# A change to a kernel

A Trainium2 kernel in Tile. Each change is traced through the code before it is run; then its result is given, and at the end why.

## The inputs

From the reference program:

~~~python
D_MODEL = 1024
BATCH = 1
SEQ = 512
DEPTH = 2
PLE_DIM = 256
GRID_W = 64
EPS = 1e-6
ROPE_THETA = 10000.0
HA = 4
DH_A = 64
DV_A = 2 * DH_A
WIDTH_A = HA * DV_A
QBLK = 128
CB = 512
CONV_W = 31
HC = 8
DC = 64
WIDTH_C = HC * DC
NA_KR = 8
NA_KC = 16
D_FF = int(math.ceil(8 * D_MODEL / 3 / 256) * 256)
COLS = [
    HA * 2 * DH_A,
    HA * 2 * DH_A,
    WIDTH_A,
    2 * CB,
    WIDTH_C,
    WIDTH_C,
    WIDTH_C,
    3 * D_MODEL,
]
SPLITS = list(np.cumsum(COLS)[:-1].tolist())
D_IN = int(sum(COLS))
kernel_name = "hybrid_diffattn_conformer_natten_block"
_drawn_inputs = setup_inputs
def setup_inputs(seed: int = 0) -> dict:
    key = jax.random.key(seed)
    ks = iter(jax.random.split(key, 32))
    L, D = DEPTH, D_MODEL
    def nrm(shape, scale):
        return jax.random.normal(next(ks), shape, jnp.float32) * scale
    def gain(shape):
        return 1.0 + nrm(shape, 0.02)
    return {
        "x": nrm((BATCH, SEQ, D), 1.0),
        "p": nrm((DEPTH, BATCH, SEQ, PLE_DIM), 1.0),
        "norm_mix": gain((L, D)),
        "w_in": nrm((L, D, D_IN), D ** -0.5),
        "lam_q1": nrm((L, DH_A), 0.1),
        "lam_k1": nrm((L, DH_A), 0.1),
        "lam_q2": nrm((L, DH_A), 0.1),
        "lam_k2": nrm((L, DH_A), 0.1),
        "subln_g": gain((L, DV_A)),
        "conv_w": nrm((L, CONV_W, 1, CB), CONV_W ** -0.5),
        "conv_b": nrm((L, CB), 0.02),
        "cln_g": gain((L, CB)),
        "cln_b": nrm((L, CB), 0.02),
        "rpb": nrm((L, HC, 2 * NA_KR - 1, 2 * NA_KC - 1), 0.02),
        "w_br_a": nrm((L, WIDTH_A, D), WIDTH_A ** -0.5),
        "w_br_b": nrm((L, CB, D), CB ** -0.5),
        "w_br_c": nrm((L, WIDTH_C, D), WIDTH_C ** -0.5),
        "w_o": nrm((L, D, D), D ** -0.5),
        "norm_ffn": gain((L, D)),
        "w_ffn_gate": nrm((L, D, D_FF), D ** -0.5),
        "w_ffn_up": nrm((L, D, D_FF), D ** -0.5),
        "w_ffn_down": nrm((L, D_FF, D), D_FF ** -0.5),
        "norm_ple": gain((L, D)),
        "w_ple_in": nrm((L, PLE_DIM, D), PLE_DIM ** -0.5),
        "w_ple_gate": nrm((L, D, D), D ** -0.5),
        "norm_final": gain((D,)),
    }
def setup_inputs(seed=0):
    import zlib
    import numpy as np
    out = dict(_drawn_inputs(seed))
    spreads = {}
    factors = {'norm_mix': 2.743,
     'subln_g': 5.781,
     'conv_b': 3.297,
     'cln_g': 5.805,
     'cln_b': 6.187,
     'rpb': 8.0,
     'norm_ffn': 3.454,
     'norm_ple': 8.0,
     'norm_final': 2.804}
    for name, (base, spread) in spreads.items():
        noise = np.random.default_rng([zlib.crc32(name.encode()), seed]).standard_normal(out[name].shape)
        drawn = base * np.exp(spread * noise) if base else spread * noise
        out[name] = __import__('jax').numpy.asarray(drawn.astype(out[name].dtype))
    for name, factor in factors.items():
        out[name] = (out[name] * factor).astype(out[name].dtype)
    return out
~~~

## The kernel

This version passes the check below. Parts that the changes do not touch are left out, as marked.

~~~python
import math
import numpy as np
import concourse.bass as bass
import concourse.bacc as bacc
import concourse.tile as tile
from concourse import mybir
from concourse.bass_utils import run_bass_kernel_spmd
from concourse.masks import make_identity
F32 = mybir.dt.float32
F32R = mybir.dt.float32r
I32 = mybir.dt.int32
AF = mybir.ActivationFunctionType
ALU = mybir.AluOpType
AX = mybir.AxisListType
PSUM = bass.MemoryType.PSUM
DRAM = bass.MemoryType.DRAM
P = 128
L = 2
S = 512
GW = 64
GR = 8
D = 1024
KD = 8
HA = 4
HC = 8
CB = 512
CON3W = 31
HALO = CON3W // 2
NA_KR = 8
NA_KC = 16
NW = 256
KEY0 = (0, 64, 192, 256)
PLE = 256
DFF = 2816
NFB = DFF // P
PARTS = (range(0, 8), range(8, 15), range(15, 22))
EPS = 1e-6
OFF_QA, OFF_KA, OFF_VA, OFF_GLU = 0, 512, 1024, 1536
OFF_QC, OFF_KC, OFF_VC, OFF_G = 2560, 3072, 3584, 4096
FILL = -1.0e30
PAR_L = 8 + 8 + 8 + 1 + 4 + 4 + 4 + 4 * CON3W
PAR = L * PAR_L + 8
WARM = 8
BG = dict(glu=2, natten=1, values=3, diff=1, gatec=2, branchc=2, gateb=4, mergea=4, mergea2=2)
FIRST = (["v"] * 4 + ["pt"] * 2 + ["y", "b"], ["y"] * 5 + ["pt"] * 2 + ["b"])
EARLY = 6
QUARTERS = (2, 4, 6)
ORDER = (0, 2, 4, 6, 1, 3, 5, 7)
GAP = 144
BACC = dict(dynamic_dma_scratch_size=1024)
def lam_init(i):
    return 0.8 - 0.6 * math.exp(-0.3 * i)
class Net:
    def __init__(self, nc, tc, a):
        self.nc, self.tc, self.a = nc, tc, a
        self.uid = 0
        self.phase = "pre"
        self.act_set = None
        self.act_now = []
        self.act_prev = []
        self.live = []
# ... lines 62 to 65 left out
        self.chunks = 0
        self.col = self.rb = self.xin = None
    def run(self, gen):
        e = [self.now, gen, self.phase]
        self.live.append(e)
        self.step(e)
        return e
    def step(self, e):
        ph, self.phase = self.phase, e[2]
        try:
            e[0] = self.now + next(e[1])
            e[2] = self.phase
        except StopIteration:
            self.live.remove(e)
        self.phase = ph
    def tick(self):
        self.now += 1
        for e in list(self.live):
            while e in self.live and e[0] <= self.now:
                self.step(e)
        if self.queue and max(self.free, self.queue[0][0]) <= self.now:
            _, gen, ph, gap = self.queue.pop(0)
            self.free = self.now + gap
            old, self.phase = self.phase, ph
            self.run(gen)
            self.phase = old
    def later(self, gen, delay, gap):
        self.queue.append((self.now + delay, gen, self.phase, gap))
    def drain(self, e):
        while e in self.live:
            self.step(e)
    def chunk(self):
        self.chunks += 1
        if self.chunks % 4 == 0:
            self.tick()
    def ready(self, fn):
        if self.rb is not None:
            fn()
        else:
            self.wait.append((self.phase, fn))
    def nm(self, s):
        self.uid += 1
        return f"{self.phase}_{s}_{self.uid}"
    def sb(self, tag, shape, dt=F32, bufs=None):
        return self.pool.tile(shape, dt, name=self.nm(tag), tag=tag, bufs=bufs or self.bufs[tag])
    def parts_of(self, tag, shape, n, dt=F32):
        t = self.sb(tag, [P, n, *shape], dt)
        return [t[:, k] for k in range(n)]
    def ps(self, tag, shape=(P, 512), dt=F32):
        return self.psum.tile(list(shape), dt, name=self.nm(tag), tag=tag, bufs=self.pbufs[tag])
    def act(self, out, in_, func, table=None, **kw):
        i = self.nc.scalar.activation(out, in_, func, **kw)
        if table is not None:
            if table != self.act_set:
                self.act_prev, self.act_now, self.act_set = self.act_now, [], table
            for q in self.act_prev:
                self.tc.add_manual_dep(
                    i.ins, q,
                    mybir.DependencyInfo(mybir.DependencyClass.NoSync, mybir.DependencyReason.DATA),
                    reason="table",
                )
            self.act_now.append(i.ins.name)
        return i
    def tt(self, out, a, b, op):
        return self.nc.vector.tensor_tensor(out, a, b, op)
    def stt(self, out, a, s, b, op0, op1):
        return self.nc.vector.scalar_tensor_tensor(out, a, s, b, op0, op1)
    def split(self, hi, lo, src):
        self.act(hi, src, AF.Copy)
        return self.tt(lo, src, hi.bitcast(F32), ALU.subtract)
    def weights(self, ap, n):
        with self.tc.high_priority(offset=min(self.w_ahead, self.tc.cur_priority - self.p0)):
            raw = self.sb("wr", [P, 1024])
            hi = self.sb("wh", [P, 1024], F32R)
            lo = self.sb("wl", [P, 1024], F32R)
            self.nc.sync.dma_start(raw[:, :n], ap[:, :n])
            self.low = self.split(hi[:, :n], lo[:, :n], raw[:, :n])
        return hi, lo
    def mm3(self, out, wh, wl, ah, al, first, last):
        mm = self.nc.tensor.matmul
        mm(out, wh, ah, start=first, stop=False)
        mm(out, wh, al, start=False, stop=False)
        mm(out, wl, ah, start=False, stop=last)
    def gemm(self, out, ap, acts, first=True, last=True):
        n = len(acts)
        for o in range(0, n, 8):
            c = min(8, n - o)
            wh, wl = self.weights(ap[:, o * P:(o + c) * P], c * P)
            for k in range(c):
                s = slice(k * P, (k + 1) * P)
                h = self.halves(acts[o + k])
                self.mm3(out, wh[:, s], wl[:, s], h[0], h[1],
                         first and o + k == 0, last and o + k == n - 1)
                self.chunk()
    def pair(self, outs, aps, acts):
        n = len(acts)
        ws = [self.weights(ap, n * P) for ap in aps]
        for ks in (range(n - 1), (n - 1,)):
            for out, (wh, wl) in zip(outs, ws):
                for k in ks:
                    s = slice(k * P, (k + 1) * P)
                    self.mm3(out, wh[:, s], wl[:, s], *self.halves(acts[k]), k == 0, k == n - 1)
                    self.chunk()
    def norm(self, sq, n, waits, done, spread=True, eps=None):
        nc = self.nc
        yield waits[0]
        st = self.ps("tr", (P, 4, P))
        for c in range(4):
            nc.tensor.transpose(st[:, c, :], sq[:, c * P:(c + 1) * P], self.ident)
        with self.tc.high_priority(offset=min(200, self.tc.cur_priority - self.p0) if n == D and self.p0 is not None else 0):
            sm = self.sb("sm", [P, 4])
            nc.vector.tensor_reduce(out=sm, in_=st, op=ALU.add, axis=AX.X)
            ms = self.sb("sm", [P, 4])
            if eps is None:
                nc.vector.tensor_scalar(ms, sm, 1.0 / n, EPS, ALU.mult, ALU.add)
            else:
                self.stt(ms, sm, 1.0 / n, eps, ALU.mult, ALU.add)
            col = self.sb("rc", [P, 4])
            nc.gpsimd.tensor_tensor(col, ms, self.power, ALU.pow)
        yield waits[1]
        bc = self.ps("tr", (P, 4, P))
        for c in range(4):
            nc.tensor.transpose(bc[:, c, :], col[:, c:c + 1].to_broadcast([P, P]), self.ident)
        bc = bc.rearrange("p a b -> p (a b)")
        done(col, self.spread(bc) if spread else bc)
    def rows(self, col, rb):
        self.col, self.rb = col, rb
        wait, self.wait = self.wait, []
        for ph, fn in wait:
            old, self.phase = self.phase, ph
            fn()
            self.phase = old
        if self.xin:
            self.renorm = self.run(self.scaled(self.xin))
            self.xin = None
    def scaled(self, xs):
        for k, x in enumerate(xs):
            yield 1
            self.tt(x, x, self.rb, ALU.mult)
            self.hs.append(self.operand(x, self.par(self.i, "mix", k), "h"))
    def main_norm(self, sq, waits=(2, 2), x=None):
        self.col = self.rb = None
        self.xin, self.hs = x, []
        self.run(self.norm(sq, D, waits, self.rows))
    def spread(self, bc):
        r = self.sb("rb", [P, 512])
        self.act(r, bc, AF.Copy)
        return r
    def operand(self, x, g, h):
        if h == "b":
            h = self.sb(h, [P, 512], F32R), self.sb(h, [P, 512], F32R)
        elif isinstance(h, str):
            h = self.sb(h, [P, 2, 512], F32R)
        hi, lo = self.halves(h)
        self.act(hi, x, AF.Copy, scale=g)
        self.low_x = self.stt(lo, x, g, hi.bitcast(F32), ALU.mult, ALU.subtract)
        return h
    def halves(self, h):
        return h if isinstance(h, tuple) else (h[:, 0, :], h[:, 1, :])
    def norm_chunk(self, k, x, g, tag, st):
        if k == KD - 1:
            self.sumsq(k, x, st)
        h = self.operand(x, g, tag)
        if k < KD - 1:
            self.sumsq(k, x, st)
        return h
    def sumsq(self, k, x, st):
        if k == 0:
            st.append(self.sb("ss", [P, 512]))
            self.act(st[0], x, AF.Square)
        else:
            q = self.sb("t", [P, 512])
            self.act(q, x, AF.Square)
            self.tt(st[0], st[0], q, ALU.add)
    def build(self):
        nc, tc, a = self.nc, self.tc, self.a
        self.bufs = dict(wr=3, wh=3, wl=3, h=8, qk=2, kh=2, v=4, pt=2, y=5, z=5, x=4, t=7, rp=4,
                         e=4, a=3, r=2, rb=1, ss=1, sm=8, rc=4, b=2, s=8)
        self.bg, self.w_ahead = BG, 400
        self.pbufs = dict(mm=3, sc=2, tr=2, av=1)
        with tc.tile_pool(name="sb", bufs=1) as self.pool, \
                tc.tile_pool(name="ps", bufs=1, space=PSUM) as self.psum, \
                tc.tile_pool(name="dr", bufs=1, space=DRAM) as dram:
            xs = dram.tile([KD, P, 512], F32, name="xs")
            self.pis = dram.tile([KD, P, 512], F32, name="pis")
            with tc.manual_schedule(engines={mybir.EngineType.PE}):
                h = self.opening()
# ... lines 253 to 256 left out
    def opening(self):
        nc, a = self.nc, self.a
        self.p0 = None
        self.parts = self.sb("par", [P, PAR], bufs=1)
        self.small()
        xc = [t for _ in range(KD // 2) for t in self.parts_of("x", [512], 2)]
        raws = [self.sb(tag, [P, 512]) for tag in ("rp", "e") for _ in range(4)]
        head = self.sb("a", [P, KD + P])
        nc.sync.dma_start(head, a["head"])
# ... lines 266 to 269 left out
        for _ in range(WARM):
            nc.tensor.matmul(warm, self.zero_r, self.zero_r[:, None, :].to_broadcast([P, 4, P]),
                             start=True, stop=True)
        his = [t[:, o:o + 512] for t in [self.sb("y", [P, 1024], F32R) for _ in range(4)]
               for o in (0, 512)]
# ... lines 275 to 277 left out
        h, st = [], []
        self.i, self.phase = 0, "glu"
        for k in range(KD):
# ... lines 281 to 283 left out
            if k == 3:
                nc.sync.dma_start(self.parts, a["par"])
            hi, lo = his[k], los[k]
            if k == 0:
# ... lines 288 to 294 left out
            if k == 0:
                self.opening_products(hi, lo, ah, al)
            for m, ps in enumerate(self.first if k else ()):
                s = slice(m * P, m * P + P)
                self.mm3(ps, hi[:, s], lo[:, s], ah, al, False, k == KD - 1)
            if k:
                self.sumsq(k - 1, xc[k - 1], st)
            if k == KD - 1:
                self.sumsq(k, xc[k], st)
# ... lines 304 to 307 left out
    def opening_products(self, hi, lo, ah, al):
        mm = self.nc.tensor.matmul
        cols = [slice(m * P, m * P + P) for m in range(len(self.first))]
        for m, ps in enumerate(self.first):
            mm(ps, hi[:, cols[m]], ah, start=True, stop=False)
            if m == 0:
                mm(ps, lo[:, cols[m]], ah, start=False, stop=False)
        for m, ps in enumerate(self.first):
            mm(ps, hi[:, cols[m]], al, start=False, stop=False)
        for m, ps in enumerate(self.first[1:], 1):
            mm(ps, lo[:, cols[m]], ah, start=False, stop=False)
    def small(self):
        for tag in ("ident", "ones"):
            self.sb(tag, [P, P], bufs=1)
        for tag in ("onesr", "zeror"):
            self.sb(tag, [P, P], F32R, bufs=1)
        for tag, n in (("b", 2 * NW), ("s", 10), ("sm", 8), ("rc", 4)):
            self.sb(tag, [P, n])
        for tag, n in (("lam", 2 * L), ("nlam", L), ("subg", L), ("power", 4)):
            self.sb(tag, [P, n], bufs=1)
        self.sb("gap", [P, GAP], bufs=1)
    def par(self, i, name, k=0):
        off = {"mix": 0, "ffn": 8, "ple": 16, "sub": 24, "cb": 25, "lg": 29, "lb": 33, "cw": 37}
        c = L * PAR_L + k if name == "fin" else i * PAR_L + off[name] + k
        return self.parts[:, c:c + 1]
    def consts(self):
        nc, a = self.nc, self.a
        self.zero_r = self.sb("zeror", [P, P], F32R, bufs=1)
        nc.vector.memset(self.zero_r.bitcast(F32), 0.0)
        self.ident = self.sb("ident", [P, P], bufs=1)
        make_identity(nc, self.ident)
        self.power = self.sb("power", [P, 4], bufs=1)
        nc.vector.memset(self.power, -0.5)
        self.ones = self.sb("ones", [P, P], bufs=1)
        nc.vector.memset(self.ones, 1.0)
        self.act(self.sb("rc", [P, 1]), self.ones[:, 0:1], AF.Sigmoid, table="sigmoid")
        self.ones_r = self.sb("onesr", [P, P], F32R, bufs=1)
        nc.vector.tensor_copy(self.ones_r, self.ones)
    def lambdas(self):
# ... lines 347 to 350 left out
        self.tt(pr, lv[:, 0, :].rearrange("p (a b) -> p a b", b=64),
                lv[:, 1, :].rearrange("p (a b) -> p a b", b=64), ALU.mult)
        ls = self.sb("lam", [P, 2 * L], bufs=1)
        nc.vector.tensor_reduce(out=ls, in_=pr, op=ALU.add, axis=AX.X)
        self.act(ls, ls, AF.Exp, table="exp")
        self.nlam = self.sb("nlam", [P, L], bufs=1)
        self.tt(self.nlam, ls[:, 0:L], ls[:, L:2 * L], ALU.subtract)
        self.subg = self.sb("subg", [P, L], bufs=1)
        for i in range(L):
            v = self.nlam[:, i:i + 1]
            nc.vector.tensor_scalar(v, v, lam_init(i), -1.0, ALU.add, ALU.mult)
            nc.vector.tensor_scalar(self.subg[:, i:i + 1], self.par(i, "sub"),
                                    1.0 - lam_init(i), None, ALU.mult)
    def layer(self, i, h, xsrc, xs):
        self.i, self.h = i, h
        zs, cs = [], []
        self.todo = self.taps(zs, cs)
        self.glu(zs)
        if i == 0:
            self.lambdas()
        yc, ya, yb = [], [], []
        sn, sd = {}, {}
        self.natten_in(0, sn, yc)
        self.drain(self.renorm)
        self.h = self.hs
        self.natten_v(sn)
        last = self.glu_last(zs)
        self.natten_in(1, sn, yc)
        next(last)
        self.natten_in(2, sn, yc)
        next(last)
        self.natten_in(3, sn, yc)
        acc, gb = [], []
        self.diff_in(0, sd, ya)
        self.diff_v(0, sd)
        self.diff_in(1, sd, ya)
        self.gate_c(acc, 0)
        self.diff_in(2, sd, ya)
        self.diff_v(1, sd)
        self.diff_in(3, sd, ya)
        for m in range(1, KD):
            self.gate_c(acc, m)
        for m in range(2):
            self.gate_b(gb, m, AF.Copy, None)
        for g in acc + gb:
            self.act(g, g, AF.Sigmoid, table="sigmoid")
        self.branch_c(acc, yc)
        for m in range(2, 4):
            self.gate_b(gb, m, AF.Sigmoid, "sigmoid")
        self.merge_a(ya, acc)
        conv = self.run(self.conv(cs, yb))
        pairs = self.inputs()
        for m in range(4, KD):
            self.gate_b(gb, m, AF.Sigmoid, "sigmoid")
            for n in ((0, 1), (2,), (3,), ())[m - 4]:
                self.input_block(pairs, n)
        self.drain(conv)
        mg = self.merge_b(yb, acc, gb)
        ws = self.pair_weights(4)
# ... lines 410 to 413 left out
    def proj(self, col0, tag="mm"):
        if self.first:
            return self.first.pop(0)
        ps = self.ps(tag)
        self.gemm(ps, self.a["w_in"][self.i, col0 // P], self.h)
        return ps
    def glu(self, zs):
        self.phase = "glu"
        if not self.first:
            self.first = [self.ps("mm") for _ in range(2)]
            self.pair(self.first, [self.a["w_in"][self.i, (OFF_GLU + o) // P] for o in (CB, 0)], self.h)
        nc = self.nc
        for j in range(3):
            sg, ta = self.sb("t", [P, 512]), self.sb("t", [P, 512])
            z = self.sb("z", [P, GW + 2 * HALO, GR])
            zs.append(z)
            pg = self.proj(OFF_GLU + CB + j * P, "sc" if self.i == 0 and j == 2 else "mm")
            def gate(pg=pg, sg=sg):
                self.tt(sg, pg, self.rb, ALU.mult)
                self.act(sg, sg, AF.Sigmoid, table="sigmoid")
            self.ready(gate)
            pa = self.proj(OFF_GLU + j * P)
            def value(j=j, pa=pa, sg=sg, ta=ta, z=z):
                self.tt(ta, pa, self.rb, ALU.mult)
                zc = self.gated(z, ta, sg)
                if j:
                    self.background(zc, self.bg["glu"])
            self.ready(value)
    def gated(self, z, a, g):
        nc = self.nc
        zc = self.tt(z[:, HALO:HALO + GW, :].rearrange("p a b -> p (a b)"), a, g, ALU.mult)
        nc.vector.memset(z[:, 0:HALO, 0:1], 0.0)
        nc.vector.memset(z[:, HALO + GW:, GR - 1:GR], 0.0)
        nc.vector.tensor_copy(z[:, 0:HALO, 1:GR], z[:, GW:GW + HALO, 0:GR - 1])
        nc.vector.tensor_copy(z[:, HALO + GW:, 0:GR - 1], z[:, HALO:2 * HALO, 1:GR])
        return zc
    def glu_last(self, zs):
        self.phase = "glu"
        sg = self.sb("t", [P, 512])
        z = self.sb("z", [P, GW + 2 * HALO, GR])
        self.act(sg, self.proj(OFF_GLU + CB + 3 * P), AF.Sigmoid, table="sigmoid")
        yield
        self.phase = "glu"
        self.gated(z, self.proj(OFF_GLU + 3 * P), sg)
        zs.append(z)
        yield
    def taps(self, zs, cs):
        for j, z in enumerate(zs):
            zf = z.rearrange("p a b -> p (a b)")
            c = self.sb("z", [P, 512])
            cs.append(c)
            for d in range(CON3W):
                w = self.par(self.i, "cw", j * CON3W + d)
                src = zf[:, d * GR:d * GR + 512]
                if d == 0:
                    yield self.nc.vector.tensor_scalar(c, src, w, self.par(self.i, "cb", j),
                                                       ALU.mult, ALU.add)
                else:
                    yield self.stt(c, src, w, c, ALU.mult, ALU.add)
    def background(self, after, n):
        ph, self.phase = self.phase, "conv"
        for _ in range(n):
            i = next(self.todo, None)
            if i is not None:
                self.tc.add_manual_dep(
                    i.ins, after.ins.name,
                    mybir.DependencyInfo(mybir.DependencyClass.NoSync, mybir.DependencyReason.DATA),
                    reason="background")
        self.phase = ph
    def conv(self, cs, ys):
        self.phase = "conv"
        nc, i = self.nc, self.i
        for _ in self.todo:
            pass
        sm = self.sb("ss", [P, 512])
        self.tt(sm, cs[0], cs[1], ALU.add)
        self.tt(sm, sm, cs[2], ALU.add)
        self.tt(sm, sm, cs[3], ALU.add)
        hi, lo = (self.sb("rp", [P, 512], F32R) for _ in range(2))
        self.split(hi, lo, sm)
        yield 2
        mu = self.ps("tr")
        nc.tensor.matmul(mu, self.ones_r, hi, start=True, stop=False)
        nc.tensor.matmul(mu, self.ones_r, lo, start=False, stop=True)
        st = []
        for j, c in enumerate(cs):
            self.stt(c, mu, -1.0 / CB, c, ALU.mult, ALU.add)
            self.sumsq(j, c, st)
        def done(col, rb):
            for j, c in enumerate(cs):
                self.tt(c, c, rb, ALU.mult)
                sg = self.sb("t", [P, 512])
                self.act(sg, c, AF.Sigmoid, table="sigmoid",
                         scale=self.par(i, "lg", j), bias=self.par(i, "lb", j))
                self.nc.vector.tensor_scalar(c, c, self.par(i, "lg", j), self.par(i, "lb", j),
                                             ALU.mult, ALU.add)
                if j % 2 == 0:
                    two = self.parts_of("qk", [2, 512], 2, F32R)
                y = two[j % 2]
                self.tt(c, c, sg, ALU.mult)
                self.split(y[:, 0, :], y[:, 1, :], c)
                ys.append(y)
        yield from self.norm(st[0], CB, (3, 1), done)
    def values(self, ap, parts):
        mm = self.nc.tensor.matmul
        accs = [self.ps("mm", (P, 2, 256)) for _ in range(2)]
        for o in range(0, KD, 4):
            wh, wl = self.weights(ap[:, o * 256:(o + 4) * 256], 1024)
            both = [(k, t) for k in range(o, o + 4) for t in range(4)]
            if o == 0:
                both.sort(key=lambda kt: kt[1] // 2)
            for n, (k, t) in enumerate(both):
                s = slice((k - o) * 256, (k - o + 1) * 256)
                out = accs[t // 2][:, t % 2, :]
                ts = slice(t * P, (t + 1) * P)
                mm(out, self.h[k][:, 0, ts], wh[:, s], start=k == 0 and t % 2 == 0,
                   stop=False, skip_group_check=True)
                mm(out, self.h[k][:, 0, ts], wl[:, s], start=False, stop=False,
                   skip_group_check=True)
                mm(out, self.h[k][:, 1, ts], wh[:, s], start=False,
                   stop=k == KD - 1 and t % 2 == 1, skip_group_check=True)
                if n % 2:
                    self.chunk()
        vs = []
        for acc in accs:
            v = self.sb("v", [P, 2, 512], F32R)
            for t in range(2):
                for hi, lo, a in parts(v[:, t], acc[:, t]):
                    self.split(hi, lo, a)
            vs.append(v)
        return vs
    def natten_in(self, pr, st, ys):
        self.phase = "natten"
        st4 = self.sb("qk", [P, 4, 512], F32R)
        k2 = self.sb("x", [P, 2, 512], F32R)
        for s, off in enumerate((OFF_QC, OFF_KC)):
            ps = self.proj(off + pr * P)
            f = 1.0 if s else 0.125
            nat, low = self.sb("kh", [P, 512], F32R), self.sb("t", [P, 512], F32R)
            if pr == 0:
                t = low.bitcast(F32)
                self.stt(t, ps, f, self.rb, ALU.mult, ALU.mult)
                ps, f = t, 1.0
            self.act(nat, ps, AF.Copy, scale=f)
            self.background(self.stt(low, ps, f, nat.bitcast(F32), ALU.mult, ALU.subtract),
                            self.bg["natten"])
            self.stack(nat, low, st4[:, 2 * s:2 * s + 2], k2 if s else None)
        ys.append(self.sb("y", [P, 2, 512], F32R))
        for n in range(4):
            self.later(self.natten_unit(pr, n // 2, n % 2, st4, k2, st, ys[pr]), 6 if pr == 3 else 5 if pr else 10, 1)
    def stack(self, nat, low, one, two):
        for n, part in enumerate((nat, low)):
            for st, r in ((one, 64 * n), (two, 64 - 64 * n)):
                for u in range(2):
                    if st is not None:
                        self.nc.sync.dma_start(st[r:r + 64, u].bitcast(F32),
                                               part[64 * u:64 * u + 64].bitcast(F32))
    def natten_v(self, st):
        self.phase = "natten"
        mm = self.nc.tensor.matmul
        accs = [self.ps(t) for t in ("mm", "mm", "av", "sc")]
        for o in range(0, KD, 2):
            wh, wl = self.weights(self.a["w_vc"][self.i][:, o * 512:(o + 2) * 512], 1024)
            self.background(self.low, self.bg["values"])
            for k in (o, o + 1):
                s = slice((k - o) * 512, (k - o + 1) * 512)
                for t, out in enumerate(accs):
                    hi, lo = (a[:, t * P:(t + 1) * P] for a in self.halves(self.h[k]))
                    mm(out, hi, wh[:, s], start=k == 0, stop=False)
# ... lines 583 to 659 left out
    def gate_c(self, acc, m):
        self.phase = "gatec"
        ps = self.proj(OFF_G + 2 * D + m * P)
        if m % 2 == 0:
            acc += self.parts_of("x", [512], 2)
        self.background(self.act(acc[m], ps, AF.Copy), self.bg["gatec"])
    def branch_c(self, acc, ys):
        self.phase = "branchc"
        for m in range(KD):
            ps = self.ps("mm")
            self.gemm(ps, self.a["w_br_c"][self.i, m], ys)
            self.background(self.tt(acc[m], acc[m], ps, ALU.mult), self.bg["branchc"])
    def merge_a(self, ys, acc):
        self.phase = "mergea"
        for m in range(KD):
            ps = self.proj(OFF_G + m * P)
            g = self.sb("t", [P, 512])
            self.background(self.act(g, ps, AF.Sigmoid, table="sigmoid"), self.bg["mergea"])
            pb = self.ps("mm")
            self.gemm(pb, self.a["w_br_a"][self.i, m], ys)
            self.tt(g, g, pb, ALU.mult)
            self.background(self.tt(acc[m], acc[m], g, ALU.add), self.bg["mergea2"])
    def gate_b(self, gs, m, func, table):
        self.phase = "gateb"
        ps = self.proj(OFF_G + D + m * P)
        if m % 2 == 0:
            gs += self.parts_of("v", [512], 2)
        self.background(self.act(gs[m], ps, func, table=table), self.bg["gateb"])
    def merge_b(self, ys, acc, gs):
        self.phase = "mergeb"
        out = []
        for m in range(KD):
            pb = self.ps("mm")
            self.gemm(pb, self.a["w_br_b"][self.i, m], ys)
            self.tt(gs[m], gs[m], pb, ALU.mult)
            self.tt(acc[m], acc[m], gs[m], ALU.add)
            mg = self.sb("y" if m < 5 else "v", [P, 2, 512], F32R)
            self.split(mg[:, 0, :], mg[:, 1, :], acc[m])
            out.append(mg)
        return out
    def scores(self, out, st4, k2, u, qs, ks):
        for n, st in enumerate((st4[:, 2 + u], k2[:, u])):
            self.nc.tensor.matmul(out, st4[:, u, qs], st[:, ks], start=n == 0, stop=n == 1)
    def diff_in(self, head, st, ys):
        self.phase = "diff"
        if head == 0:
            st["tabs"] = []
            for t in range(2):
                c = self.sb("r", [P, 512])
                self.nc.sync.dma_start(c, self.a["rope"][t])
                st["tabs"].append(c)
        st4 = self.sb("qk", [P, 4, 512], F32R)
        k2 = self.sb("x", [P, 2, 512], F32R)
        for s, off in enumerate((OFF_QA, OFF_KA)):
            ps = self.proj(off + head * P)
            raw, rot = self.sb("rp", [P, 512]), self.sb("rp", [P, 512])
            self.act(raw, ps, AF.Copy, scale=1.0 if s else 0.125)
            for b in range(4):
                o = b ^ 1
                self.nc.sync.dma_start(rot[32 * b:32 * b + 32], raw[32 * o:32 * o + 32])
            self.background(self.tt(raw, raw, st["tabs"][0], ALU.mult), self.bg["diff"])
            self.tt(rot, rot, st["tabs"][1], ALU.mult)
            self.tt(raw, raw, rot, ALU.add)
            nat, low = self.sb("kh", [P, 512], F32R), raw.bitcast(F32R)
            self.split(nat, low, raw)
            self.stack(nat, low, st4[:, 2 * s:2 * s + 2], k2 if s else None)
        box = dict(s0=self.sb("sm", [P, 4]))
        for qt in range(4):
            self.later(self.diff_unit(head, qt, st4, k2, st, box, ys), 6 if head else 7, 2)
    def diff_v(self, g, st):
        self.phase = "diff"
        st["v", g] = self.values(self.a["w_va"][self.i, g], lambda v, a: ((v[:, 0:256], v[:, 256:512], a),))
    def diff_unit(self, head, qt, st4, k2, st, box, ys):
# ... lines 733 to 735 left out
        if t == 0:
            return
        yield 3
        ats = [box[2 * half], box[2 * half + 1]]
        pps = []
        for kp in range(2):
# ... lines 742 to 747 left out
            pp = self.sb("pt", [P, 2, 2, 256], F32R)
            self.split(pp[:, 0], pp[:, 1], pt)
            pps.append(pp)
        yield 2
        if half == 0:
            box["av"] = self.ps("av")
        av = box["av"]
        cs = slice((head % 2) * P, (head % 2) * P + P)
        for kp in range(2):
            for u in range(2):
                v = st["v", head // 2][kp][:, u].rearrange("p (a b) -> p a b", a=2)
                self.mm3(av[:, half * 256:half * 256 + 256], v[:, 0, cs], v[:, 1, cs],
                         pps[kp][:, 0, u], pps[kp][:, 1, u], kp * 2 + u == 0, kp * 2 + u == 3)
        if half == 0:
            return
        eps = self.sb("sm", [P, 4])
        self.stt(eps, box["s0"], EPS, box["s0"], ALU.mult, ALU.mult)
        o = self.sb("t", [P, 512])
        sq = self.sb("ss", [P, 512])
        self.act(sq, av, AF.Square)
        self.act(o, av, AF.Copy, scale=self.subg[:, i:i + 1])
        def done(col, bc):
            self.tt(o, o, bc, ALU.mult)
            y = self.sb("y", [P, 2, 512], F32R)
            self.split(y[:, 0, :], y[:, 1, :], o)
            ys.append(y)
        yield from self.norm(sq, P, (1, 2), done, spread=False, eps=eps)
    def probs(self, st4, k2, qt, s0):
        nc, i = self.nc, self.i
        qs = slice(qt * P, (qt + 1) * P)
        m = self.sb("s", [P, 10])
        es = []
        for u in range(2):
            sc = self.ps("sc")
            self.scores(sc, st4, k2, u, qs, slice(0, 512))
            nc.vector.tensor_reduce(out=m[:, u:u + 1], in_=sc, op=ALU.max, axis=AX.X, negate=True)
            e = self.sb("e" if u else "a", [P, 512])
            self.act(e, sc, AF.Exp, table="exp", bias=m[:, u:u + 1],
                     accum_out=m[:, 3:4] if u else s0[:, qt:qt + 1])
            es.append(e)
# ... lines 788 to 792 left out
    def w_o(self, mg, xsrc):
        self.phase = "wo"
        xs, h, st, self.four = [], [], [], []
        self.zs = [self.parts_of("z", [2, 256], 2, F32R) for _ in range(4)]
        for m in range(KD):
            if m % 2 == 0:
# ... lines 799 to 809 left out
            self.tt(xo, xo, ps, ALU.add)
            h.append(self.norm_chunk(m, xo, self.par(self.i, "ffn", m), "h", st))
            xs.append(xo)
            if m == 4:
# ... lines 814 to 819 left out
    def quarters(self, x, h, j):
        one, two = slice(0, 256), slice(256, 512)
        g = lambda k: self.par(self.i, "ffn", k)
        f = []
        for k in (2 * j, 2 * j + 1):
            v = self.sb("t", [P, 512])
            self.act(v, x[k], AF.Copy, scale=g(k))
            f.append(v)
        b11, b12, b21, b22 = f[0][:, one], f[0][:, two], f[1][:, one], f[1][:, two]
# ... lines 829 to 836 left out
            d = [self.sb("rp", [P, 2, 256], F32R) for _ in range(2)]
# ... lines 838 to 847 left out
    def seven(self, wg, wu, bs, tags, spare, md, first, fb):
        nc = self.nc
        with self.tc.high_priority(offset=min(self.w_ahead, self.tc.cur_priority - self.p0)):
            lo, up = slice(0, 512), slice(512, 1024)
            g, a22 = self.sb("wr", [P, 1024]), self.sb("r", [P, 512])
# ... lines 853 to 861 left out
            ws = {}
            def halve(hi, lo, src, names):
                i = self.split(hi, lo, src)
                for q, name in enumerate(names):
                    c = slice(q * 512, q * 512 + 512)
                    ws[name] = (hi[:, c], lo[:, c])
                return i
            wide = lambda: (self.sb("wh", [P, 1024], F32R), self.sb("wl", [P, 1024], F32R))
# ... lines 870 to 880 left out
        A, C, Q = (self.ps(t, (P, 2, 256)) for t in tags)
        def product(out, w, b, first):
            wh, wl = ws[w]
            mm = nc.tensor.matmul
            for k in range(4):
                c = slice(k * P, k * P + P)
                bh, bl = bs[k][b]
                mm(out, wh[:, c], bh, start=first and k == 0, stop=False, skip_group_check=True)
                mm(out, wh[:, c], bl, start=False, stop=False, skip_group_check=True)
                mm(out, wl[:, c], bh, start=False, stop=k == 3, skip_group_check=True)
            self.chunk2()
# ... lines 892 to 915 left out
        rb = self.rb.rearrange("p (a b) -> p a b", a=2)
# ... lines 917 to 923 left out
        def rest(then):
            i = self.act(gg, gg, AF.Silu, table="silu")
            if then is not None:
                self.behind(i, then)
            self.tt(gg, gg, uu, ALU.mult)
            self.held = self.split(*self.halves(md), gg.rearrange("p a b -> p (a b)"))
        self.pending.append(rest)
    def behind(self, i, then):
        self.tc.add_manual_dep(
            i.ins, then.ins.name,
            mybir.DependencyInfo(mybir.DependencyClass.NoSync, mybir.DependencyReason.DATA),
            reason="order",
        )
    def flush(self, then=None):
        while self.pending:
            self.pending.pop(0)(then)
    def chunk2(self):
        self.halfs += 1
        if self.halfs % 2 == 0:
            self.tick()
    def ffn(self, h, x):
        self.phase = "ffn"
        i = self.i
        self.halfs, self.pending = 0, []
        st, hn, bs = [], [], self.four
# ... lines 949 to 980 left out
    def inputs(self):
        self.phase = "pin"
        pairs = []
        for k in range(2):
            r = self.sb("t", [P, 512])
            self.nc.sync.dma_start(r, self.a["pT"][self.i, k])
            hi, lo = self.sb("e", [P, 512], F32R), self.sb("e", [P, 512], F32R)
            self.split(hi, lo, r)
            pairs.append((hi, lo))
        return pairs
    def input_block(self, pairs, m):
        self.phase = "pin"
        ps = self.ps("sc")
        self.gemm(ps, self.a["w_pi"][self.i, m], pairs)
        o = self.sb("t", [P, 512])
        self.act(o, ps, AF.Copy)
        self.nc.sync.dma_start(self.pis[m], o)
    def pair_weights(self, m):
        self.phase = "pin"
        nc = self.nc
        raw = self.sb("t", [P, 2, 256])
        hi, lo = self.sb("kh", [P, 2, 256], F32R), self.sb("a", [P, 2, 256], F32R)
        with self.tc.high_priority(offset=min(self.w_ahead, self.tc.cur_priority - self.p0)):
            for b in range(2):
                nc.sync.dma_start(raw[:, b], self.a["w_pi"][self.i, m + b])
            self.split(hi, lo, raw)
        return hi, lo
    def input_pair(self, ws, pairs, m):
        self.phase = "pin"
# ... lines 1010 to 1020 left out
    def embedded(self, m):
        t = self.sb("a", [P, 512])
        self.nc.sync.dma_start(t, self.pis[m])
        return t
    def ple(self, h, x, xs, pairs):
        self.phase = "ple"
        nc, i = self.nc, self.i
        last = i == L - 1
        hn, st = [], []
# ... lines 1030 to 1042 left out
            def gate(pg=pg, g=g):
                self.tt(g, pg, self.rb, ALU.mult)
                self.act(g, g, AF.Sigmoid, table="sigmoid")
# ... lines 1046 to 1051 left out
            def rest(m=m, pi=pi, g=g):
                self.tt(g, g, pi, ALU.mult)
                self.tt(x[m], x[m], g, ALU.add)
                if last:
                    hn.append(self.sb("h", [P, 512]))
                    self.act(hn[m], x[m], AF.Copy, scale=self.par(0, "fin", m))
                    self.sumsq(m, x[m], st)
                else:
                    nc.sync.dma_start(xs[m], x[m])
                    hn.append(self.norm_chunk(m, x[m], self.par(i + 1, "mix", m), FIRST[1][m], st))
# ... lines 1062 to 1065 left out
        self.main_norm(st[0], (3, 2), x=x)
        return hn
    def gains(self):
        o = self.ps("tr", (P, 2, P))
        for u in range(2):
            g = self.par(0, "fin", KD - 2 + u)
            self.nc.tensor.transpose(o[:, u], g.to_broadcast([P, P]), self.ident)
        self.gain = self.sb("b", [P, 2 * P])
        self.act(self.gain, o.rearrange("p a b -> p (a b)"), AF.Copy)
    def final(self, h, x, pairs, hn, most):
        nc, i, mm = self.nc, self.i, self.nc.tensor.matmul
        def side_by_side(src, k0, n):
            raw = self.sb("wr", [P, n, 2, P])
            hi, lo = self.sb("wh", [P, n, 2 * P], F32R), self.sb("wl", [P, n, 2 * P], F32R)
            with self.tc.high_priority(offset=self.w_ahead):
                for b in range(2):
                    nc.sync.dma_start(raw[:, :, b], src[KD - 2 + b][:, k0 * P:(k0 + n) * P]
                                      .rearrange("p (a b) -> p a b", b=P))
                self.split(hi, lo, raw.rearrange("p a b c -> p a (b c)"))
            return [(hi[:, k], lo[:, k]) for k in range(n)]
# ... lines 1086 to 1089 left out
        def products(out, ws, acts, t, ks):
            ts = slice(t * P, (t + 1) * P)
            for k in ks:
                hi, lo = self.halves(acts[k])
                a, z = k == 0, k == len(acts) - 1
                mm(out, hi[:, ts], ws[k][0], start=a, stop=False)
                mm(out, hi[:, ts], ws[k][1], start=False, stop=False)
                mm(out, lo[:, ts], ws[k][0], start=False, stop=z)
        def turn(tag, src, t):
            o = self.ps(tag, (P, 4, P))
            for u, a in enumerate(src):
                nc.tensor.transpose(o[:, u], a[:, t * P:(t + 1) * P], self.ident)
            return o.rearrange("p a b -> p (a b)")
# ... lines 1103 to 1113 left out
            ms = self.sb("sm", [P, 1])
# ... lines 1115 to 1134 left out
        def inputs(t):
            pis.append(self.ps("sc", (P, 256)))
            products(pis[t], wi, pairs, t, range(2))
        def chunks(t):
            pair.append(turn("tr", (hn[4], hn[5], x[0], x[1]), t))
# ... lines 1140 to 1156 left out
                part = self.sb("sm", [P, 4])
# ... lines 1158 to 1177 left out
def _halves(w):
    b = _blocks(w).reshape(L, NFB, P, KD, P)
    return np.ascontiguousarray(b[:, :, :, ORDER]).reshape(L, NFB, P, D)
def _blocks(w):
    k, m = w.shape[-2:]
    lead = w.shape[:-2]
    n = len(lead)
    w = w.reshape(*lead, k // P, P, m // P, P)
    w = w.transpose(*range(n), n + 2, n + 1, n, n + 3)
    return np.ascontiguousarray(w).reshape(*lead, m // P, P, (k // P) * P)
def _vblocks(w):
    w = w.reshape(L, KD, P, 2, 256).transpose(0, 3, 2, 1, 4)
    return np.ascontiguousarray(w).reshape(L, 2, P, KD * 256)
def _wide(w):
    w = w.reshape(L, KD, P, 512).transpose(0, 2, 1, 3)
    return np.ascontiguousarray(w).reshape(L, P, KD * 512)
def _cols(v):
    v = v.reshape(-1, v.shape[-1])
    return v.reshape(v.shape[0], -1, P).transpose(2, 0, 1).reshape(P, -1)
def _token_order():
    t = np.arange(S)
    return (t % GR) * GW + t // GR
def _rope_tables():
    inv = np.float32(1.0) / (10000.0 ** (np.arange(0, 64, 2) / 64)).astype(np.float32)
    ang = np.arange(S, dtype=np.float32)[:, None] * inv[None, :]
    ang = np.concatenate([ang, ang], axis=-1)
    cos, sin = np.cos(ang), np.sin(ang)
    sin[:, :32] = -sin[:, :32]
    n = _token_order()
    return np.ascontiguousarray(
        np.stack([np.concatenate([c[n].T, c[n].T], axis=0) for c in (cos, sin)])).astype(np.float32)
# ... lines 1209 to 1211 left out
    cs = np.clip(w - NA_KC // 2, 0, GW - NA_KC)
# ... lines 1213 to 1223 left out
def _first(w):
    c = [OFF_GLU + (0 if m % 2 else CB) + m // 2 * P for m in range(4)]
    w = np.concatenate([w[:, o:o + P] for o in c], axis=1)
    return np.ascontiguousarray(w).reshape(KD, P, 4 * P)
# ... lines 1228 to 1231 left out
    par = []
# ... lines 1233 to 1246 left out
        "bias": _bias_tiles(f["rpb"]),
# ... lines 1248 to 1262 left out
def kernel(**inputs):
    arrays = _layout(inputs)
    nc = bacc.Bacc("TRN2", target_bir_lowering=False, num_devices=1, **BACC)
    a = {n: nc.dram_tensor(n, x.shape, mybir.dt.from_np(x.dtype), kind="ExternalInput").ap()
         for n, x in arrays.items()}
    a["out"] = nc.dram_tensor("out", (S, D), F32, kind="ExternalOutput").ap()
# ... lines 1269 to 1276 left out
~~~

## The check

Each version is built for the chip and then run in the instruction-level simulator with its race detector on. The run must end, and the outputs must be finite and agree with the reference within bounds. A version can fail by a data race, a semaphore race, a deadlock, NaN or inf, wrong values, a read of memory that it has not written, or a refusal by the build. The simulator fills memory that was never written with NaN and refuses most reads of bytes that still belong to an earlier tile. Tile gives a tile its slot at its first write; tiles of one tag take their slots in the order in which the code first writes them, while other ready work may be reordered; a deadlock over slots is found when the kernel is built. The race detector takes semaphore waits and drains, with what follows from them, as order. Queue order serves between TensorE's matmuls and transposes, except in the row-tile case below; on another engine it does not order a compute instruction's write after an earlier compute instruction's read, whatever the distance. It also counts as data races, when nothing orders them, two engines on one PSUM bank and 32-partition quadrant, reads included; two matmuls from different row tiles of one tiling mode into one bank and quadrant; and two Pool instructions in which different Q7 cores both read or both write the same 16 partitions, the cores being counted from each operand's start partition. A wait on an engine's compute instruction covers its earlier compute instructions. Most reads of SBUF or PSUM bytes last written under another tensor's name are refused, padding included.

## Change 1, to the kernel above

~~~diff
--- before.py
+++ after.py
@@ -25,6 +25,7 @@
 HC = 8
 CB = 512
 CON3W = 31
+NEAR = 2
 HALO = CON3W // 2
 NA_KR = 8
 NA_KC = 16
@@ -229,9 +230,9 @@
         if k < KD - 1:
             self.sumsq(k, x, st)
         return h
-    def sumsq(self, k, x, st):
+    def sumsq(self, k, x, st, tag="ss"):
         if k == 0:
-            st.append(self.sb("ss", [P, 512]))
+            st.append(self.sb(tag, [P, 512]))
             self.act(st[0], x, AF.Square)
         else:
             q = self.sb("t", [P, 512])
@@ -381,6 +382,8 @@
         next(last)
         self.natten_in(3, sn, yc)
         acc, gb = [], []
+        self.phase, self.fars = "conv", []
+        self.far = self.run(self.far_taps(zs, self.fars))
         self.diff_in(0, sd, ya)
         self.diff_v(0, sd)
         self.diff_in(1, sd, ya)
@@ -458,8 +461,8 @@
         zs.append(z)
         yield
     def taps(self, zs, cs):
-        for j, z in enumerate(zs):
-            zf = z.rearrange("p a b -> p (a b)")
+        for j in range(NEAR):
+            zf = zs[j].rearrange("p a b -> p (a b)")
             c = self.sb("z", [P, 512])
             cs.append(c)
             for d in range(CON3W):
@@ -470,6 +473,22 @@
                                                        ALU.mult, ALU.add)
                 else:
                     yield self.stt(c, src, w, c, ALU.mult, ALU.add)
+    def far_taps(self, zs, cs):
+        zf = [z.rearrange("p a b -> p (a b)") for z in zs]
+        for tag in ("rb", "ss"):
+            cs.append(self.sb(tag, [P, 512], bufs=1))
+        for d in range(CON3W):
+            for j in range(NEAR, 4):
+                w = self.par(self.i, "cw", j * CON3W + d)
+                src = zf[j][:, d * GR:d * GR + 512]
+                c = cs[j - NEAR]
+                if d == 0:
+                    self.act(c, src, AF.Identity, scale=w, bias=self.par(self.i, "cb", j))
+                else:
+                    p = self.sb("b", [P, 512])
+                    self.act(p, src, AF.Copy, scale=w)
+                    self.nc.gpsimd.dma_start(c, p, accum_op=ALU.add)
+                yield 1
     def background(self, after, n):
         ph, self.phase = self.phase, "conv"
         for _ in range(n):
@@ -485,7 +504,9 @@
         nc, i = self.nc, self.i
         for _ in self.todo:
             pass
-        sm = self.sb("ss", [P, 512])
+        self.drain(self.far)
+        cs = cs + self.fars
+        sm = self.sb("rp", [P, 512])
         self.tt(sm, cs[0], cs[1], ALU.add)
         self.tt(sm, sm, cs[2], ALU.add)
         self.tt(sm, sm, cs[3], ALU.add)
@@ -498,7 +519,7 @@
         st = []
         for j, c in enumerate(cs):
             self.stt(c, mu, -1.0 / CB, c, ALU.mult, ALU.add)
-            self.sumsq(j, c, st)
+            self.sumsq(j, c, st, "rp")
         def done(col, rb):
             for j, c in enumerate(cs):
                 self.tt(c, c, rb, ALU.mult)
@@ -763,7 +784,7 @@
         eps = self.sb("sm", [P, 4])
         self.stt(eps, box["s0"], EPS, box["s0"], ALU.mult, ALU.mult)
         o = self.sb("t", [P, 512])
-        sq = self.sb("ss", [P, 512])
+        sq = self.sb("t", [P, 512])
         self.act(sq, av, AF.Square)
         self.act(o, av, AF.Copy, scale=self.subg[:, i:i + 1])
         def done(col, bc):
~~~

### Trace

1. The diff, hunk by hunk.
 - `NEAR = 2` is a new constant.
 - `sumsq` takes a `tag`, default `"ss"`, for its first tile.
 - `layer` starts `far_taps(zs, self.fars)` after `natten_in(3, ...)`, under phase "conv".
 - `taps` covers j = 0, 1 only, tag "z".
 - `far_taps` is new: accumulators under tags "rb" and "ss" with `bufs=1`, products under tag "b", ACT writes, and accumulating DMAs from the Pool queue.
 - `conv` drains `self.far`, appends `self.fars` to `cs`, and moves `sm` to tag "rp".
 - `conv` calls `sumsq(j, c, st, "rp")`, which moves its `st[0]` from "ss" to "rp".
 - `diff_unit` moves `sq` from "ss" to "t".

2. Does `far_taps` see all four z tiles? `glu` appends three, for j = 0..2. `glu_last` appends the fourth after its second `self.proj`, before its second `yield`, and `layer` calls `next(last)` twice before the new lines. So `zf` has four entries, and `zf[2]` and `zf[3]` exist. The z tile is [P, 64+30, 8], or 752 columns. The last slice, d = 30, is `240:752`, which is in bounds.

3. `taps` is a lazy generator, and `zs[j]` is read when the body advances. The first `next(self.todo)` comes from `value` with j = 1, when zs[0] and zs[1] are already appended, so no index error arises. The "z" tag has 5 slots: zs take four, c0 the fifth, and c1 needs the slot of zs[0], which is released after the 31 taps of c0 that come earlier in code. That closes.

4. Operands of the new ACT writes. `self.act(c, src, AF.Identity, scale=w, bias=self.par(...))` uses [P, 1] columns of `self.parts`; `self.act(p, src, AF.Copy, scale=w)` has the same form as `self.act(hi, x, AF.Copy, scale=g)` in `operand`. The accumulate is issued from gpsimd, and the Trainium skill's DMA page ties per-element accumulate to SWDGE, which is that queue. Both sides are F32 in SBUF, so there is no cast. Nothing illegal shows.

5. Can the accumulates on one c overtake each other? For j = 2: d = 0 writes c on ACT, then d = 1..30 give 30 accumulating DMAs into the same tile. The same page says that two DMAs on one queue are not ordered and that an accumulate must wait for the earlier one's semaphore. Each of these DMAs writes the tile c, and Tile tracks write-after-write on tile accesses and emits the semaphore waits itself. The first one follows the ACT write of c by the same tracking. That question closes on Tile's dependency tracking.

6. Tag "b", 2 slots. `p` is 512 columns and `small` reserved `("b", 2 * NW)`, also 512, so no growth. Each p is read by one DMA and then released: d = 1 takes one slot for j = 2 and one for j = 3, and d = 2 waits for those DMAs. The bias users of "b" lie in `natten_unit`, whose lines are left out, so their interleaving is not judged.

7. Who holds "ss" while `cs[3]` (the far tile for j = 3) occupies it? In the printed lines, the users are `sumsq` with the default tag, `conv` and `diff_unit`. The last two were moved by this diff: `sm` and `st[0]` to "rp", `sq` to "t". In conv, "rp" has 4 slots and holds sm, hi, lo and st[0]; that fits. `diff_unit` adds one "t" tile to a tag of 7. The next default `sumsq` is in the w_o phase, after the convolution has finished with c. No overlap is visible for "ss".

8. Who holds "rb" while `cs[2]` (the far tile for j = 2) occupies it? `bufs` prints `rb=1`, and `far_taps` passes `bufs=1`. Before it, the tag's tile is the main norm's row tile. Its printed readers in this layer up to that point are `gate`, `value`, `natten_in` with pr == 0 and `scaled`, the last finished by `self.drain(self.renorm)`. All of them precede `natten_in(3)`, so the far tile can get the slot. Its first write is the Identity ACT at d = 0.

9. The other writer of "rb" is `spread`: `r = self.sb("rb", [P, 512])`, then `self.act(r, bc, AF.Copy)`. `norm` reaches it through `done(col, self.spread(bc) if spread else bc)` with `spread=True` by default. `conv` ends with `yield from self.norm(st[0], CB, (3, 1), done)` and passes no `spread`, so it does call `spread`. `diff_unit` passes `spread=False`, so it does not. Is the far tile in "rb" finished by the time conv's `spread` writes r?

10. Following conv: `cs = cs + self.fars` makes cs = [z-tile, z-tile, rb-tile, ss-tile]. `sm` reads cs[2]; `self.stt(c, mu, -1.0 / CB, c, ...)` rewrites it; `sumsq` squares it. Then `norm` makes the column and the transposes into `bc`, and `spread` allocates r. After that, `done` runs for j = 0..3: `self.tt(c, c, rb, ALU.mult)`. At j = 0 and 1, c sits in "z" slots. At j = 2, c is the far tile in the single "rb" slot, and the operand `rb` is r, of the same tag. Four more accesses of that c follow: the Sigmoid, `tensor_scalar`, `self.tt(c, c, sg, ALU.mult)` and `split`.

11. Slot accounting for "rb", one slot. Occupant: cs[2]. Its release depends on all its accessors, including the j = 2 multiplication by r. The first write of r, the ACT copy in `spread`, needs the slot and so waits for that release. The multiplication needs r's data. Cycle: r's write → release of cs[2] → `tt(c, c, rb)` → r's write. No reordering helps, because the data dependency runs through r itself.

12. Could a second slot or another name break the cycle? The new code asks for one buffer, `self.bufs["rb"]` is 1 where printed, and the diff alters no entry of that dictionary. Could conv take `rb` from `self.rb` instead? No: `done`'s `rb` is its parameter, which is the return value of `spread`. Could cs[2] be copied elsewhere first? `cs + self.fars` only joins lists. The cycle stands in layer 0 already.

13. Left-out lines of `natten_unit`, `diff_unit` and `layer` are not needed for this finding: `far_taps`, `conv`, `norm`, `spread` and `bufs` are printed whole where it matters.

14. Weighing: the accumulating DMA chain is the conspicuous new access, but Tile's write-after-write tracking orders it. The "ss" tag was cleared of its in-window users, while the "rb" tag was not: conv's own norm needs that one slot while cs[2] still lives there and still has to be multiplied by its content. This holds on every schedule and is met while slots are assigned, before any simulation. The forecast is a deadlock over the "rb" slot, found by the build.

Verdict before the run: it deadlocks (chance of passing: 3 in 100).

### Result

The version deadlocked.

~~~text
DeadlockException: Deadlock detected!
Tile ffn_r_1072_5360 (needed by I-5364, InstDMACopy from kernel.py::880) is waiting for a slot of tag 'r' of pool 'sb' (bufs=2); all of that tag's slots are held by ffn_r_1036_5086, ffn_r_1057_5231.
Tile wo_x_941_4656 (needed by I-4657, InstDMACopy from kernel.py::822) is waiting for a slot of tag 'x' of pool 'sb' (bufs=4); all of that tag's slots are held by gatec_x_442_2154, gatec_x_582_2876, gatec_x_616_3038, gatec_x_646_3185.
Tile conv_rb_877_4353 (needed by I-4354, InstActivation from kernel.py::118) is waiting for a slot of tag 'rb' of pool 'sb' (bufs=1); all of that tag's slots are held by conv_rb_291_1424.
Tile mergeb_wh_911_4527 (needed by I-4530, InstActivation from kernel.py::118) is waiting for a slot of tag 'wh' of pool 'sb' (bufs=3); all of that tag's slots are held by mergeb_wh_896_4455, mergeb_wh_901_4479, mergeb_wh_906_4503.
Tile mergeb_wr_925_4598 (needed by I-4601, InstDMACopy from kernel.py::142) is waiting for a slot of tag 'wr' of pool 'sb' (bufs=3); all of that tag's slots are held by mergeb_wr_910_4526, mergeb_wr_915_4550, mergeb_wr_920_4574.
If the tiles on a line above must be live at the same time, raise bufs= for their tag or give some of them another tag.
  line 1290, in kernel: with tile.TileContext(nc) as tc:
~~~

## Trying a fix

Step 11 found this. `conv_rb_291_1424` is the far tile `cs[2]`; `conv_rb_877_4353`, needed by I-4354, is the row tile of `spread` in conv's norm. The single "rb" slot cannot hold both. Conv's norm must provide its row values without a second "rb" tile.

~~~diff
--- before.py
+++ after.py
@@ -535,5 +535,5 @@
                 self.split(y[:, 0, :], y[:, 1, :], c)
                 ys.append(y)
-        yield from self.norm(st[0], CB, (3, 1), done)
+        yield from self.norm(st[0], CB, (3, 1), done, spread=False)
     def values(self, ap, parts):
         mm = self.nc.tensor.matmul
~~~

With `spread=False`, `done` multiplies each c by the PSUM tile "tr", as `diff_unit` does; only one input is in PSUM. No new "rb" tile is written, so `cs[2]` releases its slot after its last use. The "tr" slot stays held for four Vector multiplications that need only c and bc, which closes no cycle. The other four lines follow from the stalled convolution. Left are faults hidden so far, chiefly the accumulating DMAs in the simulator. Chance of passing: 77 in 100.

The patched version passed the check.

The run confirms that the build finds a slot order and that outputs pass; it was not run on a chip. The patch cures the fault and keeps the whole change. It gives up the early release of one of two "tr" slots, now held through four multiplications instead of one copy. A second "rb" slot, in `bufs` and in `far_taps`, is another place to mend; whether it fits was not tried.

## Why change 1 failed

The deciding rule comes from how Tile gives slots: a tag with one slot cannot hold two tiles when the first must still be read together with the second, because release waits for every accessor. Before the change all four `cs` were "z" tiles, so "rb" was free when conv's norm called `spread`.

On a chip. The build stops while the instructions are being ordered, so no program exists and nothing reaches a chip.

The trace in hindsight. Steps 9 to 11 decided it.

Step 10 miscounts: "Four more accesses of that c follow". Four calls follow, but `split` issues an activation and a subtract that both read c, so five instructions do. The cycle is unaffected.

The result confirms step 8, that the far tile did get the slot. Step 6 left the bias users of "b" open because of left-out lines. Neither 'b' nor 'ss' is among the waiting tags, and the patched version keeps both uses and passes. No second fault showed, and the accumulating DMAs of step 5 passed the check as well.

To carry over. When a change parks a long-lived tile in a tag with one slot, list every later allocation of that tag, including those inside shared helpers. Check whether any access still to come of the parked tile needs the new tile's data, directly or through other instructions; being combined with it is one case.
